# A change to a kernel

A Trainium2 kernel in Tile. Each change is traced through the code before it is run; then its result is given, and at the end why.

## The inputs

From the reference program:

~~~python
D_MODEL = 1024
BATCH = 1
SEQ = 1024
DEPTH = 1
SSM_GROUP = 16
SSM_GROUPS = D_MODEL // 32
SSM_WIDTH = SSM_GROUP * SSM_GROUPS
SSM_STATE = 64
DT_MIN = 1e-3
DT_MAX = 1e-1
FOX_HEAD_DIM = 64
FOX_HEADS = D_MODEL // 128
FOX_WIDTH = FOX_HEADS * FOX_HEAD_DIM
Q_BLOCK = 128
MEM_LEN = 256
MEM_HEADS = 4
MEM_HEAD_DIM = 128
MEM_WIDTH = MEM_HEADS * MEM_HEAD_DIM
FFN_HIDDEN = -(-8 * D_MODEL // (3 * 256)) * 256
N_BRANCHES = 2
RMS_EPS = 1e-6
SPLIT_Q = SSM_WIDTH
SPLIT_K = SPLIT_Q + FOX_WIDTH
SPLIT_V = SPLIT_K + FOX_WIDTH
SPLIT_F = SPLIT_V + FOX_WIDTH
SPLIT_G = SPLIT_F + FOX_HEADS
IN_WIDTH = SPLIT_G + N_BRANCHES * D_MODEL
kernel_name = "hybrid_s5_fox_gated_block"
~~~

The reference program's inputs, by name, type and shape:

~~~text
x: float32 [1, 1024, 1024]
mem: float32 [1, 256, 1024]
norm_mix: float32 [1, 1024]
w_in: float32 [1, 1024, 4104]
b_forget: float32 [1, 8]
lam_re: float32 [1, 32, 64]
lam_im: float32 [1, 32, 64]
log_dt: float32 [1, 32]
b_re: float32 [1, 32, 64, 16]
b_im: float32 [1, 32, 64, 16]
c_re: float32 [1, 32, 16, 64]
c_im: float32 [1, 32, 16, 64]
d_skip: float32 [1, 512]
w_glu: float32 [1, 512, 2048]
w_fox_o: float32 [1, 512, 1024]
w_mix_out: float32 [1, 1024, 1024]
norm_mem_q: float32 [1, 1024]
norm_mem_kv: float32 [1, 1024]
w_mem_q: float32 [1, 1024, 512]
w_mem_kv: float32 [1, 1024, 1024]
w_mem_o: float32 [1, 512, 1024]
norm_ffn: float32 [1, 1024]
w_ffn_in: float32 [1, 1024, 5632]
w_ffn_out: float32 [1, 2816, 1024]
norm_final: float32 [1024]
~~~

## The kernel

This version passes the check below. Parts that the changes do not touch are left out, as marked.

~~~python
from collections import namedtuple
from contextlib import ExitStack
import concourse.bass as bass
import concourse.tile as tile
from concourse import mybir
from concourse.masks import make_identity
from concourse._compat import with_exitstack
F32 = mybir.dt.float32
F32R = mybir.dt.float32r
I32 = mybir.dt.int32
BF16 = mybir.dt.bfloat16
AF = mybir.ActivationFunctionType
# ... lines 13 to 16 left out
P = 128
D = 1024
L = 1024
# ... lines 20 to 22 left out
DH = 64
ML = 256
MH = 4
FH = 2816
EPS = 1e-6
SLOT = 1040
WSLOT = 1088
# ... lines 30 to 38 stand in the diff
Fm Fn G D0 D1 D2 F0 F1 D3 F2 F3 X24 Qm Qn R-1 Tm0 Tm1 Tm2 Tm3 Em0 Em1 W0 Em2 Em3 X6 W1 K0 D4 W2 K1 Q0 M D5 W3 j0 Q1 R0 k0 F4 K2 Q2 j1 W4 k1 S0v K3 F5 Q3 R1 j2 S1v W5 k2 V0 D6 j3 S2v k3 V1 S3v F6 | F7 D7 L T00 E00 T01 E01 T02 E02 T03 E03 W6 Q4 Q5 R2
T04 E04 T05 E05 V2 D8 T06 E06 T07 E07 W7 V3 S4v S5v W8 v D9 U00 Q6 Q7 R3 S6v S7v W9 Da u00
T10 E10 T11 E11 U10 Wa T12 E12 T13 E13 Db u10 T14 E14 U20 Wb T15 E15 T16 E16 T17 E17 u20 U30 P0 u30 P1 U01 P2 u01 U11 u11 P3 U21 P4 u21 U31 P5 u31
"""
EXTRA = (5, 8, 8, 10, 11, 11, 14, 15, 15, 17, 18, 18, 21, 22, 22, 24, 24, 25, 25, 28, 29, 29, 31)
MAGIC = 12582912.0
RSQRT_BITS = 1597463007.0
# ... lines 46 to 52 left out
MULT = [*range(1, 9), *range(0, 128, 8), *range(0, 1024, 128)]
# ... lines 54 to 62 left out
class Act:
    def __init__(self, pool, tag, bufs, nk, n, kg=2, name="a", lazy=False):
        self.kg, self.width = kg, D // kg
        def mk(s, k, h):
            return pool.tile([P, D], F32R, tag=tag, bufs=bufs, name=f"{name}{s}{k}_{h}") \
                .rearrange("p (k c) -> p k c", k=kg)
        def half(h):
            for k in range(nk // kg):
                for s, t in (("h", self.hi), ("l", self.lo)):
                    t[k][h] = mk(s, k, h)
        n_h = n // self.width
        self.hi, self.lo = [[[None] * n_h for _ in range(nk // kg)] for _ in range(2)]
        self.half = half
# ... lines 76 to 87 left out
def weave(main, side, lead=0):
    n, m, done = len(main) - lead, len(side), 0
    for i, f in enumerate(main):
# ... lines 91 to 95 left out
class Shared:
    def __init__(self, pool):
        self.pool = pool
    def tmp(self, name, dt=F32):
        return self.pool.tile([P, D], dt, tag="tmp", bufs=6, name=name)
    def half(self, name, dt=F32):
        return self.pool.tile([P, 512], dt, tag="half", bufs=8, name=name)
class Block:
    BANKS = {"mm": 3, "sc": 2, "pv": 2, "misc": 1}
    def __init__(self, ctx, tc):
        self.tc, self.nc = tc, tc.nc
        nc = self.nc
        self.V, self.A, self.G, self.T, self.S = nc.vector, nc.scalar, nc.gpsimd, nc.tensor, nc.sync
        self.const = ctx.enter_context(tc.tile_pool(name="const", bufs=1))
        self.small = ctx.enter_context(tc.tile_pool(name="small", bufs=3))
        self.wpool = ctx.enter_context(tc.tile_pool(name="wpool", bufs=4))
        self.dram = ctx.enter_context(tc.tile_pool(name="dram", bufs=1, space=DRAM))
# ... lines 113 to 119 left out
    def bank(self, tag=None):
        if tag is None:
            self.nbank = (self.nbank + 1) % 5
            tag = ("mm", "sc", "mm", "sc", "mm")[self.nbank]
        return self.psum.tile([P, 512], F32, tag=tag, bufs=self.BANKS[tag], name=tag)
    def wload(self, src, pool_lo=False):
        cols = src.shape[-1]
        raw = self.wpool.tile([P, SLOT], F32, tag="raw", bufs=2, name="raw")
        self.S.dma_start(raw[:, :cols], src)
        hi = self.wpool.tile([P, WSLOT], F32R, tag="whi", name="whi")
        lo = self.wpool.tile([P, WSLOT], F32R, tag="wlo", name="wlo")
        self.split(hi[:, :cols], lo[:, :cols], raw[:, :cols], pool_lo)
        return hi, lo
    def wblock(self, src, nk, pool_lo=False):
        n = src.shape[-1]
        return tuple(t[:, :n].rearrange("p (k c) -> p k c", k=nk) for t in self.wload(src, pool_lo))
    def mm3(self, ps, lh, ll, rh, rl, first, last):
        T = self.T
        T.matmul(ps, lh, rh, start=first, stop=False)
        T.matmul(ps, lh, rl, start=False, stop=False)
        T.matmul(ps, ll, rh, start=False, stop=last)
    def gemm_t(self, ps, wh, wl, act, h, nk, k0=0):
        for k in range(nk):
            rh, rl = act.rhs(k, h)
            self.mm3(ps, wh[:, k0 + k, :], wl[:, k0 + k, :], rh, rl, k == 0, k == nk - 1)
    def split(self, hi, lo, src, pool_lo=False):
        self.A.copy(hi, src)
        (self.G if pool_lo else self.V).tensor_sub(lo, src, f32(hi))
    def rstd(self, src):
        ss = self.small.tile([P, 2], F32, name="ss")
        for i in range(2):
            self.A.activation(self.junk, src[:, 512 * i:512 * i + 512], AF.Square, scale=1.0 / 32, accum_out=ss[:, i:i + 1])
        return self.rsqrt(ss, parts=2)
    def rsqrt(self, ms, parts=1):
        G, n = self.G, ms.shape[-1] // parts
# ... lines 155 to 159 left out
        G.tensor_tensor(out=r, in0=v, in1=self.mhalf[:, 0:n], op=ALU.pow)
        G.tensor_tensor(out=t, in0=r, in1=r, op=ALU.mult)
        G.tensor_tensor(out=t, in0=t, in1=v, op=ALU.mult)
        G.tensor_scalar(out=t, in0=t, scalar1=-0.5, scalar2=1.5, op0=ALU.mult, op1=ALU.add)
        G.tensor_tensor(out=r, in0=t, in1=r, op=ALU.mult)
        return r
    def rsqrt_dve(self, a, b):
        V = self.V
        v, m, ri = [self.small.tile([P, 1], dt, name=s) for s, dt in (("fv", F32), ("fm", F32), ("fr", I32))]
        r = f32(ri)
        V.tensor_scalar(out=v, in0=a, scalar1=b, scalar2=None, op0=ALU.add)
        V.tensor_scalar(out=ri, in0=v.bitcast(I32), scalar1=-0.5, scalar2=RSQRT_BITS, op0=ALU.mult, op1=ALU.add)
        V.tensor_scalar(out=m, in0=v, scalar1=-0.5, scalar2=None, op0=ALU.mult)
        for _ in range(3):
# ... lines 174 to 176 left out
    def bcast_gain(self, pool, g):
        gb = pool.tile([P, D], F32, tag="gbc", bufs=1, name="gbc")
        self.S.dma_start(gb, g.partition_broadcast(P))
        return gb
    def norm_scale(self, xs, src, r, gb, pool=False):
# ... lines 182 to 187 left out
        ps = self.bank(bank)
# ... lines 189 to 199 left out
        ps = self.bank("misc")
        one = self.ident.bitcast(BF16)
        for _ in range(n):
            self.T.matmul(ps[:, :2 * P], one[:, :P], one, start=True, stop=True)
    def exp_parts(self, tile_, X):
        V = self.V
        xc, k, r, p = [tile_(s) for s in ("xc", "k", "r", "p")]
        V.tensor_scalar(out=xc, in0=X, scalar1=-87.0, scalar2=88.0, op0=ALU.max, op1=ALU.min)
        V.tensor_scalar(out=k, in0=xc, scalar1=INV_LN2, scalar2=MAGIC, op0=ALU.mult, op1=ALU.add)
        V.tensor_scalar(out=k, in0=k, scalar1=-MAGIC, scalar2=None, op0=ALU.add)
        V.scalar_tensor_tensor(out=r, in0=k, scalar=-LN2_HI, in1=xc, op0=ALU.mult, op1=ALU.add)
        V.scalar_tensor_tensor(out=r, in0=k, scalar=-LN2_LO, in1=r, op0=ALU.mult, op1=ALU.add)
        V.tensor_scalar(out=p, in0=r, scalar1=EXP_C[0], scalar2=None, op0=ALU.mult)
# ... lines 213 to 215 left out
        V.tensor_scalar(out=ib, in0=k, scalar1=127.0, scalar2=8388608.0, op0=ALU.add, op1=ALU.mult)
        return p, f32(ib)
    def sincos(self, pool, tmp_pool, X, n, tag):
        V = self.V
# ... lines 220 to 222 left out
        V.tensor_scalar(out=k, in0=X, scalar1=INV_2PI, scalar2=MAGIC, op0=ALU.mult, op1=ALU.add)
        V.tensor_scalar(out=k, in0=k, scalar1=-MAGIC, scalar2=None, op0=ALU.add)
        V.scalar_tensor_tensor(out=h, in0=k, scalar=-TWO_PI_1, in1=X, op0=ALU.mult, op1=ALU.add)
        V.scalar_tensor_tensor(out=h, in0=k, scalar=-TWO_PI_2, in1=h, op0=ALU.mult, op1=ALU.add)
        V.scalar_tensor_tensor(out=h, in0=k, scalar=-TWO_PI_3, in1=h, op0=ALU.mult, op1=ALU.add)
        V.tensor_scalar(out=h, in0=h, scalar1=0.5, scalar2=None, op0=ALU.mult)
        V.tensor_mul(h2, h, h)
        V.tensor_scalar(out=s, in0=h2, scalar1=SIN_C[0], scalar2=None, op0=ALU.mult)
        for a in SIN_C[1:]:
            V.scalar_tensor_tensor(out=s, in0=s, scalar=a, in1=h2, op0=ALU.add, op1=ALU.mult)
        V.scalar_tensor_tensor(out=s, in0=s, scalar=1.0, in1=h, op0=ALU.add, op1=ALU.mult)
        V.tensor_scalar(out=c, in0=h2, scalar1=COS_C[0], scalar2=None, op0=ALU.mult)
        for a in COS_C[1:]:
            V.scalar_tensor_tensor(out=c, in0=c, scalar=a, in1=h2, op0=ALU.add, op1=ALU.mult)
        sn, cs = tl("sn"), tl("cs")
        V.scalar_tensor_tensor(out=sn, in0=c, scalar=1.0, in1=s, op0=ALU.add, op1=ALU.mult)
        V.tensor_scalar(out=sn, in0=sn, scalar1=2.0, scalar2=None, op0=ALU.mult)
        V.tensor_mul(cs, s, s)
        V.tensor_scalar(out=cs, in0=cs, scalar1=-2.0, scalar2=1.0, op0=ALU.mult, op1=ALU.add)
        return sn, cs, s
@with_exitstack
def hybrid_block_kernel(ctx: ExitStack, tc: tile.TileContext, x, mem, norm_in, w_u, w_qk, w_v, w_gate, b_forget,
                        ssm_par, w_glu, w_fox_o, w_mix_out, norm_mem_q, w_mem_q, w_mem_kv, w_mem_o,
                        norm_ffn, w_ffn_in, w_ffn_out, norm_final, out):
    B = Block(ctx, tc)
    nc, V, A, G, T, S = B.nc, B.V, B.A, B.G, B.T, B.S
# ... lines 249 to 255 left out
    gate_d = B.dram.tile([2 * D, L], F32, name="gate_d")
# ... lines 257 to 262 left out
    big = ctx.enter_context(tc.tile_pool(name="big", bufs=16))
    uT = Act(big, "big", 16, 8, L, name="u")
    with tc.tile_pool(name="ssm", bufs=1) as sp:
        s5 = S5(B, sp, ssm_par)
        with tc.tile_pool(name="xin", bufs=1) as xp:
            stage_in(B, xp, s5, x, mem, norm_in, w_u, w_mem_kv, uT, u_d, kv_d)
        with tc.tile_pool(name="qp", bufs=1, reuse_waits="tile") as qp:
            stage_ssm(B, s5, qp, uT, w_gate, gate_d, u_d, y_d, yo_d, w_ffn_in, f_d)
    sh = Shared(ctx.enter_context(tc.tile_pool(name="sh", bufs=1, reuse_waits="tile")))
    glu = Glu(B, sh, big, yo_d, w_glu, gate_d)
    with tc.tile_pool(name="fox", bufs=1, reuse_waits="tile") as fp:
        Fox(B, fp, sh, uT, w_qk, w_v, b_forget[0], cum_d, rd_d, att_d).run(
            glu, mix_sums(B, sh, w_mix_out, ms_d))
    with tc.tile_pool(name="st2", bufs=1, reuse_waits="tile") as s2:
        stage_tail(B, big, s2, sh, xt, glu, att_d, gate_d, kv_d, w_fox_o, w_mix_out, ms_d, f_d, norm_mem_q, w_mem_q,
                   w_mem_o, norm_ffn[0], w_ffn_in, w_ffn_out, norm_final, out)
def stage_in(B, xp, s5, x, mem, norm_in, w_u, w_mem_kv, uT, u_d, kv_d):
    V, A, T, S, small = B.V, B.A, B.T, B.S, B.small
    junk = xp.tile([P, D], BF16, name="junk")
    mT = Act(xp, "mT", 4, 8, ML, kg=4, name="m")
    tiles, ss, rs, raw, w, ps, us, kv = {}, {}, {}, {}, {}, {}, [], []
    names = {"m": -2, "n": -1, **{str(t): t for t in range(NT)}}
    gain = xp.tile([P, 16], F32, name="gain")
    def fetch(t):
        tiles[t] = xp.tile([P, D], F32, tag="xt", bufs=8, name="xt")
        S.dma_start(tiles[t], mem[(t + 2) * P:(t + 3) * P, :] if t < 0 else x[t * P:(t + 1) * P, :])
# ... lines 289 to 299 left out
    def scale(t, on):
# ... lines 301 to 328 left out
    def wget(i):
        raw[i] = xp.tile([P, D], F32, tag="raw", bufs=2, name="rawx") if i % 4 > 1 else \
            B.wpool.tile([P, SLOT], F32, tag="raw", bufs=2, name="raw")[:, :D]
        S.dma_start(raw[i], w_mem_kv[i] if i < 8 else w_u[i - 8])
    def wsplit(i, pool):
        hl = [B.wpool.tile([P, WSLOT], F32R, tag=t_, name=t_)[:, :D] for t_ in ("whi", "wlo")]
# ... lines 335 to 348 left out
    def keys_out(h):
        if not kv:
            kv.extend(xp.tile([P, D], F32R, tag="kv", bufs=4, name="kv") for _ in range(4))
        cs = slice(h * ML, (h + 1) * ML)
# ... lines 353 to 372 left out
    def ssm_in(q, h):
        ps["u", q, h] = B.bank("mm")
        B.gemm_t(ps["u", q, h], *w[8 + q], uT, h, 8)
    def ssm_out(q, h):
# ... lines 377 to 379 left out
        A.copy(uv[:, :, 64 * h:64 * h + 64], ps.pop(("u", q, h)).rearrange("p (c t) -> p t c", t=8))
# ... lines 381 to 383 left out
    half = lambda a: (-1 if a[0] == "m" else int(a[0]), int(a[1]))
    acts = {"F": lambda a: fetch(names[a]), "G": lambda a: S.dma_start(gain, norm_in), "Q": lambda a: square(names[a]),
            "R": lambda a: root(int(a)), "M": lambda a: spread(), "S": lambda a: scale(names[a[0]], a[1:]),
            "T": lambda a: turn(*half(a)), "E": lambda a: evac(*half(a)),
# ... lines 388 to 390 left out
            "u": lambda a: ssm_out(int(a[0]), int(a[1])), "L": lambda a: s5.load(),
            "P": lambda a: next(prep, None), "X": lambda a: B.warm(int(a))}
    def take(steps):
        for step in steps.split():
            acts[step[0]](step[1:])
    first, rest = ORDER_IN.split("|")
    A.activation(junk[:, 0:2], B.mhalf, AF.Square)
    with B.tc.manual_schedule():
        take(first)
    B.tc.no_sync_barrier()
    take(rest)
def ffn_operands(B, pool, w_ffn_in, f_d, j):
    V, S = B.V, B.S
    r = {}
    def fetch():
        for i in range(2):
            r[i] = pool.tile([P, D], F32, name=f"fr{i}")
            S.dma_start(r[i], w_ffn_in[j, i])
    def put(n, src):
        st = pool.tile([P, D], F32R, tag="fst", bufs=2, name="fst")
        B.split(st[:, :512], st[:, 512:], src)
# ... lines 412 to 417 left out
    return [fetch] + [lambda n=n: step(n) for n in (1, 2, 3, 5, 6, 4, 7)]
def y_operands(B, pool, y_d, yo_d, p):
    V, S = B.V, B.S
    r = {}
    def fetch():
        for h in range(2):
            r[h] = pool.tile([P, D], F32, name=f"fr{h}")
            for q in range(2):
                S.dma_start(r[h][:, 512 * q:512 * q + 512].rearrange("p (t c) -> p t c", t=4),
                            y_d[2 * p + q, 4 * h:4 * h + 4].rearrange("t m g c -> (m g) t c"))
    def put(n, src):
        st = pool.tile([P, D], F32R, tag="fst", bufs=2, name="fst")
        B.split(st[:, :512], st[:, 512:], src)
# ... lines 431 to 443 left out
    return [fetch] + [lambda n=n: step(n) for n in (1, 2, 5, 7, 6, 3)]
def stage_ssm(B, s5, qp, uT, w_gate, gate_d, u_d, y_d, yo_d, w_ffn_in, f_d):
    A, S = B.A, B.S
    s5.qp = qp
    w, gs = {}, {}
    def gate(j, h):
        if h == 0:
            w[j] = B.wblock(w_gate[j], 8)
        ps = B.bank()
        B.gemm_t(ps, *w[j], uT, h, 8)
        if h == 0:
            gs[j] = qp.tile([P, D], F32, tag="gs", bufs=2, name="gs")
        done = A.activation(by_step(gs[j], h), columns_of(ps), AF.Sigmoid).ins
        if h == 1:
            A.dma_start(gate_d[j * P:(j + 1) * P, :], gs.pop(j))
        return done
    gates = [lambda j=j, h=h: gate(j, h) for j in range(16) for h in range(2)]
    s5.weights(0)
    todo = {}
    for q in range(4):
        todo[4 + 7 * q] = [lambda q=q: s5.turn_weights(q)]
        todo[5 + 7 * q] = [lambda q=q: s5.states(q, u_d)] + ([lambda q=q: s5.weights(q + 1)] if q < 3 else [])
        todo[9 + 7 * q] = [lambda q=q: s5.out(q), lambda q=q: s5.store(q, y_d)]
# ... lines 467 to 469 left out
    for i, f in enumerate(gates):
        for g in todo.get(i, []):
            g()
        if i in EXTRA:
            with B.tc.issue_after(done):
                for _ in range(EXTRA.count(i)):
                    extra.pop(0)()
# ... lines 477 to 479 left out
def mix_sums(B, sh, w_mix_out, ms_d):
    w = {}
    def fetch(p):
        w[p] = sh.tmp("wm1"), sh.tmp("wm2")
        for i in range(2):
            B.S.dma_start(w[p][i], w_mix_out[2 * p + i])
    def sums(p, part):
        w1, w2 = w[p]
        b11, b12, b21, b22 = w1[:, :512], w1[:, 512:], w2[:, :512], w2[:, 512:]
        for n, o, i in ((5, b11, b12), (7, b12, b22), (6, b22, b11), (4, b21, b22))[2 * part:2 * part + 2]:
            B.V.tensor_add(o, o, i)
            B.S.dma_start(ms_d[n, p // 2][:, 512 * (p % 2):512 * (p % 2) + 512], o)
    return [[lambda p=p: fetch(p) for p in range(4)], [lambda p=p, i=i: sums(p, i) for p in range(4) for i in range(2)]]
def stage_tail(B, big, s2, sh, x, glu, att_d, gate_d, kv_d, w_fox_o, w_mix_out, ms_d, f_d, g_cols, w_mem_q, w_mem_o, g_ffn,
               w_ffn_in, w_ffn_out, g_fin, out):
    nc, V, A, G, T, S, small, ident = B.nc, B.V, B.A, B.G, B.T, B.S, B.small, B.ident
    NS2 = 16
    def bslot(dt=F32, name="b"):
        return big.tile([P, D], dt, tag="big", name=name)
    def slot(dt=F32, name="t"):
        return s2.tile([P, D], dt, tag="t", bufs=NS2, name=name)
    tmp = sh.tmp
    def load(src, name):
        t_ = sh.half(name)
        S.dma_start(t_, src)
# ... lines 505 to 534 stand in the diff
        def op(n):
            src = {1: a11, 2: a12, 5: a21, 6: a11, 3: a12, 4: a22}.get(n)
            if n == 7:
                src = sh.half("m7")
                V.tensor_sub(src, a11, a21)
            elif n == 5:
                V.tensor_sub(a21, a22, a21)
            elif n == 6:
                V.scalar_tensor_tensor(out=a11, in0=a21, scalar=-1.0, in1=a11, op0=ALU.mult, op1=ALU.subtract)
            elif n == 3:
                V.scalar_tensor_tensor(out=a12, in0=a11, scalar=-1.0, in1=a12, op0=ALU.mult, op1=ALU.subtract)
            late = p == 1 or p == 2 and n not in (3, 4)
            t_ = (bslot if late else slot)(F32R, "mo")
            ops[n, p] = t_[:, :512], t_[:, 512:]
            B.split(*ops[n, p], src)
        return [(i, p, lambda n=n: op(n)) for i, n in enumerate((1, 2, 7, 5, 6, 3, 4))]
    def drain(n):
# ... lines 552 to 591 stand in the diff
    msets = [[B.bank(t_) for t_ in tags] for tags in (("mm", "mm", "mm", "sc"), ("misc", "pv", "pv", "sc"))]
    wm = {}
    def residual(t):
        H[t] = bslot(name=f"h{t}")
        S.dma_start(H[t], x[t])
    def mix_weights(n):
        for q in range(2):
            raw = B.wpool.tile([P, SLOT], F32, tag="raw", bufs=2, name="raw")[:, :D]
            if n > 3:
                S.dma_start(raw, ms_d[n, q])
            else:
                for i in range(2):
                    S.dma_start(raw[:, 512 * i:512 * i + 512],
                                w_mix_out[2 * (2 * q + i) + (n > 1)][:, 512 * (n > 2):512 * (n > 2) + 512])
            hl = [B.wpool.tile([P, WSLOT], F32R, tag=t_, name=t_)[:, :D] for t_ in ("whi", "wlo")]
            B.split(*hl, raw)
            for i in range(2):
                wm[n, 2 * q + i] = [t_[:, 512 * i:512 * i + 512] for t_ in hl]
    def mix(n, p, i):
        hi, lo = ops[n, p]
        wh, wl = wm[n, p]
        ps = msets[n in (2, 7, 4)][i]
        gi = slice(i * P, (i + 1) * P)
        for k, (l_, r_) in enumerate(((hi, wh), (hi, wl), (lo, wh))):
# ... lines 616 to 621 left out
        V.tensor_tensor(out=h, in0=h, in1=msets[n in (2, 7, 4)][i], op=op)
# ... lines 623 to 625 left out
    def norm_rows(t):
        xs = xss[t] = bslot(name="xs")
        V.tensor_scalar(out=xs, in0=H[t], scalar1=B.rstd(H[t]), scalar2=None, op0=ALU.mult)
    def norm_cols(half, k):
        ps = B.bank(("misc", "pv", "pv")[k % 3])
        for i in range(4):
            T.transpose(ps[:, i * P:(i + 1) * P], xss[4 * half + i][:, k * P:(k + 1) * P], ident)
        g = gcol[:, k:k + 1]
        hi, lo = u2.rhs(k, half)
        A.activation(hi, ps, AF.Copy, scale=g)
        V.scalar_tensor_tensor(out=lo, in0=ps, scalar=g, in1=f32(hi), op0=ALU.mult, op1=ALU.subtract)
    mix_weights(1)
    drain(2)
# ... lines 639 to 641 left out
    for m, n in enumerate(MORDER[:5]):
        for p in range(4):
            for i in range(4):
                mix(n, p, i)
            drain(3)
# ... lines 647 to 652 left out
    u2.half(0)
    steps = [(n, i) for n in (4, 3) for i in range(4)]
    for m, (n, i) in enumerate(steps):
# ... lines 656 to 663 left out
        if m % 4 == 3:
            wq += [B.wblock(w_mem_q[h], 8) for h in range(len(wq), len(wq) + 2)]
    u2.half(1)
    qT = Act(big, "big", 16, 4, L, name="mq")
    def mem_q(h, hf):
        ps = B.bank()
        B.gemm_t(ps, *wq[h], u2, hf, 8)
        B.split(*qT.rhs(h, hf), ps)
# ... lines 672 to 679 left out
    kth, ktl, vh, vl = [slot(F32R, "kv") for _ in range(4)]
    gf = B.bcast_gain(s2, g_ffn)
    sc = float(DH * 2) ** -0.5
    pts, oT, pes = {}, {}, {}
    def mem_scores(hf, b, tt):
        t = 4 * hf + tt
        pe = sh.half("pe")
        mx = small.tile([P, 2], F32, name="mx")
        sm = small.tile([P, 2], F32, name="sm")
        ps = B.bank("mm")
# ... lines 690 to 694 left out
        V.tensor_reduce(out=mx, in_=ps.rearrange("p (h k) -> p h k", h=2), axis=AX.X, op=ALU.max)
        V.tensor_scalar(out=mx, in0=mx, scalar1=-sc, scalar2=None, op0=ALU.mult)
        for i in range(2):
            A.activation(pe[:, i * ML:(i + 1) * ML], ps[:, i * ML:(i + 1) * ML], AF.Exp, bias=mx[:, i:i + 1],
                         scale=sc, accum_out=sm[:, i:i + 1])
        V.reciprocal(sm, sm)
        pev = pe.rearrange("p (h k) -> p h k", h=2)
        G.tensor_tensor(out=pev, in0=pev, in1=sm.unsqueeze(2).to_broadcast([P, 2, ML]), op=ALU.mult)
        pes[hf, b, tt] = pe
    def mem_turn(hf, b, tt):
        pe = pes.pop((hf, b, tt))
        if tt == 0:
            pts[b] = [(tmp("pth", F32R), tmp("ptl", F32R)) for _ in range(2)]
        pt = B.bank("misc")
        for i in range(4):
            T.transpose(pt[:, i * P:(i + 1) * P], pe[:, i * P:(i + 1) * P], ident)
        for i in range(2):
            hi, lo = [p_.rearrange("p (k c) -> p k c", k=2)[:, :, tt * P:(tt + 1) * P] for p_ in pts[b][i]]
            B.split(hi, lo, pt[:, 2 * i * P:2 * (i + 1) * P].rearrange("p (k c) -> p k c", k=2))
    def mem_values(hf, b):
        if b == 0:
            oT[hf] = [[(bslot if hf else slot)(F32R, n) for _ in range(2)] for n in ("oh", "ol")]
        oh, ol = oT[hf]
        for i in range(2):
            ps = B.bank("pv")
            for kt in range(2):
                cs = slice(kt * 512 + (2 * b + i) * P, kt * 512 + (2 * b + i + 1) * P)
                ks = slice(512 * kt, 512 * kt + 512)
                B.mm3(ps, vh[:, cs], vl[:, cs], pts[b][i][0][:, ks], pts[b][i][1][:, ks], kt == 0, kt == 1)
            B.split(oh[b][:, i * 512:(i + 1) * 512], ol[b][:, i * 512:(i + 1) * 512], ps)
# ... lines 725 to 734 left out
    steps = [(hf, b, tt) for hf in range(2) for b in range(2) for tt in range(4)]
# ... lines 736 to 771 left out
        ps = [B.turn(xs, b, ("misc", "pv")[b]) for b in range(2)]
# ... lines 773 to 786 left out
        V.scalar_tensor_tensor(out=a12, in0=a11, scalar=-1.0, in1=a12, op0=ALU.mult, op1=ALU.subtract)
# ... lines 788 to 797 left out
    raws, wts, ev = {}, {}, {}
    def w_fetch(j):
        raws[j] = B.wpool.tile([P, SLOT], F32, tag="raw", bufs=2, name="raw")[:, :D], tmp("rawb")
# ... lines 801 to 807 left out
    def ring(tag):
        return lambda dt, name: B.wpool.tile([P, WSLOT], dt, tag=tag, name=tag)[:, :D]
    def wpair():
        return [B.wpool.tile([P, WSLOT], F32R, tag=t_, name=t_)[:, :D] for t_ in ("whi", "wlo")]
# ... lines 812 to 862 left out
        V.scalar_tensor_tensor(out=c1, in0=c1, scalar=-1.0, in1=b3, op0=ALU.mult, op1=ALU.subtract)
# ... lines 864 to 867 left out
        V.scalar_tensor_tensor(out=g[:, :512], in0=b1, scalar=-1.0, in1=a0, op0=ALU.mult, op1=ALU.mult)
# ... lines 869 to 879 left out
    def gated(p):
        ge, go = gs.pop(2 * p), gs.pop(2 * p + 1)
        a11, a21, a12, a22 = ge[:, :512], ge[:, 512:], go[:, :512], go[:, 512:]
        s24, s3 = slot(name="s24"), sh.half("s3")
        for n, a_ in ((1, a11), (2, a12), (4, a22)):
            S.dma_start(c_d[n, p], a_)
        V.tensor_sub(s3, a11, a21)
        V.tensor_sub(a21, a22, a21)
        V.scalar_tensor_tensor(out=s24[:, :512], in0=a21, scalar=-1.0, in1=a11, op0=ALU.mult, op1=ALU.subtract)
        V.scalar_tensor_tensor(out=s24[:, 512:], in0=s24[:, :512], scalar=-1.0, in1=a12, op0=ALU.mult,
                               op1=ALU.subtract)
        for n, a_ in ((7, s3), (5, a21), (6, s24[:, :512]), (3, s24[:, 512:])):
            S.dma_start(c_d[n, p], a_)
# ... lines 893 to 935 left out
    for j in range(2, NF):
# ... lines 937 to 945 left out
        if j % 2:
            out_fetch(j // 2, f.ins)
        else:
            gated(j // 2 - 1)
# ... lines 950 to 954 left out
    def o_get(m):
        n, p = seq[m]
        r_ = slot(name="or")
# ... lines 958 to 964 left out
        hl = wpair() if m < 4 else (bslot(F32R, "oh"), bslot(F32R, "ol"))
        B.split(*hl, r_)
        ops[m] = hl
    def o_mm(m, i):
        n, p = seq[m]
        hi, lo = ops[m]
        ps = sets[n in (2, 7, 4)][i]
        gi = slice(i * P, (i + 1) * P)
        for k, (l_, r_) in enumerate(((hi, hi), (hi, lo), (lo, hi))):
# ... lines 974 to 979 left out
        V.tensor_tensor(out=h, in0=h, in1=sets[n in (2, 7, 4)][i], op=op)
    def square(t, c):
        return A.activation(B.junk, Hf[t][:, 512 * c:512 * c + 512], AF.Square, scale=1.0 / 32,
                     accum_out=ssq[:, 2 * t + c:2 * t + c + 1])
    def finish(t):
        r = B.rsqrt(ssq[:, 2 * t:2 * t + 2], parts=2)
        for c in range(2):
            cs = slice(512 * c, 512 * c + 512)
# ... lines 988 to 992 left out
    sets = [[B.bank(t_) for t_ in ("sc", "sc", "misc", "mm")]]
# ... lines 994 to 998 left out
    gated(NP - 1)
    out_sums(NP - 1, 1)
    gfin = B.bcast_gain(s2, g_fin)
    sets.append([B.bank(t_) for t_ in ("mm", "mm", "pv", "pv")])
    for m, (n, p) in enumerate(seq):
# ... lines 1004 to 1009 left out
        if n < 3 and p in (2, 4, 6, 8):
            t = 4 * (n - 1) + p // 2 - 1
            Hf[t] = slot(name="hf")
# ... lines 1013 to 1021 left out
    h0, h1 = slice(0, 512), slice(512, D)
    rs, hg = {}, {}
    for i in range(2):
        raw = B.wpool.tile([P, SLOT], F32, tag="raw", bufs=2, name="hg")
        hg[2 * i], hg[2 * i + 1] = raw[:, h0], raw[:, h1]
    def gained(t, out_, cs):
        V.tensor_mul(out_, Hf[t][:, cs], gfin[:, cs])
    def scaled(t, on, cs):
        src = Hf[t][:, cs] if cs is h0 else hg[t]
        if on is A:
            A.activation(Hf[t][:, cs], src, AF.Copy, scale=rs[t])
        else:
            V.tensor_scalar(out=Hf[t][:, cs], in0=src, scalar1=rs[t], scalar2=None, op0=ALU.mult)
    def store(t, cs, q=S):
# ... lines 1036 to 1046 left out
    V.tensor_scalar(out=part, in0=ssq[:, 6:7], scalar1=EPS, scalar2=None, op0=ALU.add)
    with B.tc.manual_schedule():
# ... lines 1049 to 1056 left out
        store(0, slice(0, D))
# ... lines 1058 to 1060 left out
        store(1, slice(0, D))
# ... lines 1062 to 1064 left out
        store(2, slice(0, D))
        rs[3] = B.rsqrt_dve(part, ssq[:, 7:8])
        scaled(3, V, h1)
        store(3, h1)
        scaled(3, A, h0)
        store(3, h0, A)
# ... lines 1071 to 1087 stand in the diff
        for i, n in enumerate(names):
            self.w[j, n] = [t[:, 256 * i:256 * i + 256].rearrange("p (k c) -> p k c", k=2) for t in pair]
    def sums(self, j):
        G = self.B.G
# ... lines 1092 to 1097 stand in the diff
        wh, wl = self.w.pop((j, n))
        for k in range(2):
            hi, lo = self.y[n, k]
            for i, (l_, r_) in enumerate(((wh, hi), (wh, lo), (wl, hi))):
                self.B.T.matmul(ps, l_[:, k, :], r_, start=first and k == 0 and i == 0, stop=k == 1 and i == 2,
                                skip_group_check=True)
    def steps(self, j):
        B, ev = self.B, self.ev
# ... lines 1106 to 1112 stand in the diff
            b2 = B.bank("mm" if j < 3 else "sc")
            self.prod(j, 2, b2, True)
            B.V.tensor_add(self.out[j][:, :512], self.out[j][:, :512], b2)
        def p6():
            self.prod(j, 6, ev[j, 1], False)
            B.A.copy(self.out[j][:, 512:], ev[j, 1])
        def p7():
            ev[j, 3] = B.bank("mm" if early else "pv")
            self.prod(j, 7, ev[j, 3], True)
        def p5():
            if early:
                t = self.sh.tmp("gv")
                self.val[j] = t[:, :512], t[:, 512:]
            else:
                self.val[j] = [self.sh.half("gv") for _ in range(2)]
            v = self.val[j][1]
            self.prod(j, 5, ev[j, 1], False)
            B.A.copy(v, ev[j, 1])
# ... lines 1131 to 1150 stand in the diff
    def load(self):
        raw = self.sp.tile([P, 1584 + len(MULT)], F32, name="par")
        self.B.S.dma_start(raw, self.raw)
        v3 = lambda o: raw[:, o:o + 256].rearrange("p (j n) -> p j n", j=16)
        self.par = raw[:, 0:48]
        self.cT, self.braw = [v3(48), v3(304)], [v3(560), v3(816)]
        self.dm = raw[:, 1072:1584].rearrange("p (g m) -> p g m", g=GRP)
        self.mult = raw[:, 1584:]
    def prepare(self, xp):
        B, sp, cT, bb, par = self.B, self.sp, self.cT, self.braw, self.par
        V, A, G = B.V, B.A, B.G
# ... lines 1162 to 1166 left out
        V.scalar_tensor_tensor(out=dt, in0=p_, scalar=1.0, in1=s_, op0=ALU.add, op1=ALU.mult)
# ... lines 1168 to 1177 left out
        V.scalar_tensor_tensor(out=R.rearrange("p j k -> p (j k)"), in0=p_, scalar=1.0, in1=s_, op0=ALU.add, op1=ALU.mult)
        p1, s1 = [t_.rearrange("p (j k) -> p j k", j=16)[:, :, 0] for t_ in (p_, s_)]
        em = pt("em", [16])
        V.scalar_tensor_tensor(out=em, in0=s1, scalar=-1.0, in1=s1, op0=ALU.add, op1=ALU.bypass)
# ... lines 1182 to 1185 left out
        sn, cs, sh = [t_.rearrange("p (j k) -> p j k", j=16)
# ... lines 1187 to 1192 left out
        for t_, tr in zip(self.la, (cs, sn)):
            V.tensor_mul(t_, R, tr[:, :, 0:8])
        for t_, s2 in zip(self.ld, self.la):
# ... lines 1196 to 1200 left out
        V.tensor_mul(t1, sh[:, :, 0], sh[:, :, 0])
# ... lines 1202 to 1234 left out
    def slot(self, name, bufs=1):
        return self.qp.tile([P, D], F32, tag=name, bufs=bufs, name=name)
    def weights(self, q):
        B, t2 = self.B, self.t2
        V, A, G = B.V, B.A, B.G
        j4 = slice(4 * q, 4 * q + 4)
# ... lines 1241 to 1253 left out
        Gm = self.slot("Gm", 2)
# ... lines 1255 to 1257 left out
        for o in range(2):
            G.tensor_tensor(out=gv[0], in0=bpow(self.la[0], 8), in1=bvec(self.cT[o], 8), op=ALU.mult)
            G.tensor_tensor(out=gv[1], in0=bpow(self.la[1], 8), in1=bvec(self.cT[1 - o], 8), op=ALU.mult)
            for two in range(2):
                h = slice(64 * two, 64 * two + 64)
# ... lines 1263 to 1282 left out
    def turn_weights(self, q):
        B = self.B
        V, A, G, T, S = B.V, B.A, B.G, B.T, B.S
# ... lines 1286 to 1305 left out
    def states(self, q, u_d):
        B, t2 = self.B, self.t2
        V, A, G, T, S = B.V, B.A, B.G, B.T, B.S
# ... lines 1309 to 1360 left out
class Fox:
# ... lines 1362 to 1364 left out
    def values_of_v(self, fetches, sums):
# ... lines 1366 to 1379 left out
        for b, (c0, n) in ((1, (256, 264)), (0, (0, 256))):
            for t in range(NT):
# ... lines 1382 to 1397 left out
                if i in (1, 2, 3, 4, 10, 12, 13, 14):
                    if i < 8:
                        sums.pop(0)()
                    else:
                        with B.tc.issue_after(self.logged):
                            sums.pop(0)()
                if i in (3, 5):
                    fetches[2 + i // 5]()
    def log_forget(self):
        B, fp, V, S = self.B, self.fp, self.B.V, self.B.S
        bfb = self.bfb
        both = self.sh.half("logf"), self.sh.half("logf")
        tmp = [t_[:, 64 * i:64 * i + 64] for t_ in both for i in range(8)]
        xl, ax, ee, s_, s2 = tmp[:5]
        V.tensor_tensor(out=xl.rearrange("p (t h) -> p t h", t=NT), in0=self.fl,
# ... lines 1413 to 1415 left out
        pp, sc = B.exp_parts(lambda s: tmp[5 + "xc k r p ib".split().index(s)], ax)
        V.scalar_tensor_tensor(out=ee, in0=pp, scalar=1.0, in1=sc, op0=ALU.add, op1=ALU.mult)
# ... lines 1418 to 1426 left out
        self.logged = V.scalar_tensor_tensor(out=xl, in0=ee, scalar=-2.0, in1=xl, op0=ALU.mult, op1=ALU.add).ins
        self.logf = xl
    def cumulate(self):
        B, fp, xl = self.B, self.fp, self.logf
        V, A, G, T, S = B.V, B.A, B.G, B.T, B.S
        cum = fp.tile([NH, L], F32, tag="num", name="cum")
        ones8 = self.sh.half("ones8")[0:NH]
        G.memset(ones8, 1.0)
        for b in range(2):
            ps = B.bank(("misc", "pv")[b])
# ... lines 1437 to 1443 left out
        for b in range(2):
            cs = slice(512 * b, 512 * b + 512)
# ... lines 1446 to 1448 left out
    def setup(self):
        fp, G = self.fp, self.B.G
        self.hb = [[self.sh.tmp("hb", F32R) if i == 0 else fp.tile([P, L], F32R, name=f"hb{s}") for s in range(4)]
# ... lines 1452 to 1465 left out
    def project(self, h):
# ... lines 1467 to 1469 left out
        def load():
            raw = B.wpool.tile([P, SLOT], F32, tag="raw", bufs=2, name="raw")[:, :D]
            S.dma_start(raw, self.w_qk[h])
            wh = B.wpool.tile([P, WSLOT], F32R, tag="whi", name="whi")[:, :D]
            wl = B.wpool.tile([P, WSLOT], F32R, tag="wlo", name="wlo")[:, :D]
            B.split(wh, wl, raw)
            self.pj[h] = [t.rearrange("p (k c) -> p k c", k=8) for t in (wh, wl)]
        def part(hf, k):
            if k == 0:
                self.pj[h, hf] = B.bank("mm")
# ... lines 1480 to 1482 left out
        def evac(hf):
            cs = slice(512 * hf, 512 * hf + 512)
            S.dma_start(f32(K1[64:66, cs]), self.cum_d[h][:, cs])
            S.dma_start(f32(Q1[66:68, cs]), self.cum_d[h][:, cs])
            ps = self.pj.pop((h, hf))
            A.activation(Q1[0:64, cs], ps[0:64, :], AF.Copy, scale=0.125)
# ... lines 1489 to 1492 left out
            A.activation(Q2[0:64, cs], ps[0:64, :], AF.Copy, scale=0.125)
            A.copy(K2[64:128, cs], ps[64:128, :])
        return Projection(load, [lambda hf=hf, k=k: part(hf, k) for hf in range(2) for k in range(8)],
                          [lambda: evac(0), lambda: evac(1)])
    def row_max(self, h):
        B = self.B
        K1, K2, Q1, Q2 = self.hb[h % 2]
        def unit(qb, b):
# ... lines 1501 to 1505 left out
            ps = B.bank("misc" if qb%2 else "mm")
            B.T.matmul(ps[:, :n], Q1[0:68, qb * P:(qb + 1) * P], K1[0:68, 512 * b:512 * b + n], start=True, stop=True)
            if b == qb // 4:
                B.V.tensor_tensor_reduce(out=B.junk[:, :n], in0=ps[:, :n], in1=self.tri[:, 512 - n:512], scale=1.0,
# ... lines 1510 to 1513 left out
    def max_row(self, h):
        B = self.B
        mc = self.mc.pop(h)
        B.V.tensor_tensor(out=mc[:, 0, :], in0=mc[:, 0, :], in1=mc[:, 1, :], op=ALU.max)
        pm = B.bank("misc")
# ... lines 1519 to 1522 left out
    def scores(self, h, qc, kt):
        B, fp = self.B, self.fp
        V, A, G, T = B.V, B.A, B.G, B.T
        K1, K2, Q1, Q2 = self.hb[h % 2]
        off = max(0, kt * P - 512 * qc)
        q = slice(512 * qc + off, 512 * qc + 512)
        k = slice(kt * P, (kt + 1) * P)
        ps = B.bank("sc")
        T.matmul(ps[:, off:], K1[0:69, k], Q1[0:69, q], start=True, stop=False)
        T.matmul(ps[:, off:], K2[:, k], Q2[:, q], start=False, stop=True)
        if kt * P >= 512 * qc:
            V.tensor_add(ps[:, off:off + P], ps[:, off:off + P], self.trk)
# ... lines 1535 to 1541 stand in the diff
        else:
            A.copy(ph[:, off:], pf[:, off:])
            V.tensor_sub(pl[:, off:], pf[:, off:], f32(ph[:, off:]))
        self.hi_todo.append((h, qc, kt, off, ph, pl))
    def values_hi(self):
        u = h, qc, kt, off, ph, pl = self.hi_todo.pop(0)
        self.lo_todo.append(u)
        if kt == 0:
            if qc == 0:
                self.num[h] = self.fp.tile([65, L], F32, tag="num", name="num")
            self.pvs[h, qc] = self.B.bank("pv")
        ps = self.pvs[h, qc]
        va, vl = self.vh[kt // 2][:, kt % 2, h, :], self.vl[kt // 2][:, kt % 2, h * DH:(h + 1) * DH]
        self.B.T.matmul(ps[0:65, off:], va, ph[:, off:], start=kt == 0, stop=False)
        self.B.T.matmul(ps[0:64, off:], vl, ph[:, off:], start=False, stop=False)
    def values_lo(self):
        h, qc, kt, off, ph, pl = self.lo_todo.pop(0)
        ps = self.pvs[h, qc]
        last = kt == 4 * qc + 3
        self.B.T.matmul(ps[0:65, off:], self.vh[kt // 2][:, kt % 2, h, :], pl[:, off:], start=False, stop=last)
# ... lines 1562 to 1565 left out
    def finish(self, h):
        B, S = self.B, self.B.S
        num = self.num.pop(h)
# ... lines 1569 to 1573 left out
        self.spread[h] = S.dma_start(rb, self.rd_d[h].partition_broadcast(64)).ins
# ... lines 1575 to 1577 left out
        B.split(hi, lo, num[0:64, :])
        for i, a in enumerate((hi, lo)):
            S.dma_start(self.att_d[i, h * DH:(h + 1) * DH, :], f32(a))
    def run(self, glu, extra):
        B, fp, S = self.B, self.fp, self.B.S
        self.values_of_v(*extra)
        self.setup()
        def load_y(n):
# ... lines 1586 to 1591 stand in the diff
            pro[h].load()
        for f in pro[0].parts[:8] + pro[0].evac[:1] + pro[0].parts[8:] + pro[0].evac[1:]:
            f()
        for f in pro[1].parts[:8] + pro[1].evac[:1]:
            f()
        weave(pro[1].parts[8:], self.row_max(0))
# ... lines 1598 to 1600 left out
        for h in range(NH):
            side = {i: [] for i in range(12)}
            late = h == NH - 2
            if late:
                for i, f in enumerate(pro[h + 1].parts[8:]):
                    side[i // 2].append(f)
                side[3].append(pro[h + 1].evac[1])
            if h + 1 < NH:
                for i, f in enumerate(self.row_max(h + 1)):
                    side[(RSLOT_LATE if late else RSLOT)[i]].append(f)
                side[9].append(lambda: self.max_row(h + 1))
            if h + 2 < NH:
                n = 8 if h + 3 == NH else 16
                for i, f in enumerate(pro[h + 2].parts[:n]):
# ... lines 1615 to 1617 left out
                    side[11].append(pro[h + 2].evac[1])
            if h + 3 < NH:
                side[5].append(pro[h + 3].load)
            if late:
                for i, n in YLATE:
                    side[i].append(lambda n=n: load_y(n))
                side[GSLOT[0]].append(lambda: glu.load(0))
# ... lines 1625 to 1632 stand in the diff
            for i, u in enumerate(units):
                self.scores(h, *u)
                for f in side[i]:
                    f()
                if len(self.hi_todo) > 2:
                    self.values_hi()
# ... lines 1639 to 1644 left out
def _laid_out(inputs):
# ... lines 1646 to 1655 left out
    glu = f["w_glu"][0].reshape(4, 8, 16, 2 * D).transpose(0, 2, 1, 3)[[0, 2, 1, 3]].reshape(512, 2 * D)
    pair = lambda a: a.reshape(16, 2 * 64).T
# ... lines 1658 to 1661 left out
    par = np.concatenate([pair(f["lam_re"][0]), pair(f["lam_im"][0]), np.repeat(f["log_dt"][0].reshape(16, 2), 64, axis=1).T,
# ... lines 1663 to 1667 left out
    out = {
# ... lines 1669 to 1675 left out
        "w_glu": np.concatenate([columns(glu[:, D:], P), columns(glu[:, :D], P)], axis=2),
        "w_fox_o": columns(f["w_fox_o"][0], 2 * P),
# ... lines 1678 to 1688 left out
def kernel(**inputs):
# ... lines 1690 to 1699 left out
    for i, (shape, dtype) in enumerate(_OUTS):
# ... lines 1701 to 1707 left out
~~~

## The check

Each version is built for the chip and then run in the instruction-level simulator with its race detector on. The run must end, and the outputs must be finite and agree with the reference within bounds. A version can fail by a data race, a semaphore race, a deadlock, NaN or inf, wrong values, a read of memory that it has not written, or a refusal by the build. The simulator fills memory that was never written with NaN and refuses most reads of bytes that still belong to an earlier tile. Tile gives a tile its slot at its first write; tiles of one tag take their slots in the order in which the code first writes them, while other ready work may be reordered; a deadlock over slots is found when the kernel is built.

## Change 1, to the kernel above

~~~diff
--- before.py
+++ after.py
@@ -30,9 +30,10 @@
 NEG = -1.0e30
 PSLOT = (0, 0, 1, 2, 3, 3, 4, 5, 5, 6, 7, 8, 9, 10, 10, 11)
 RSLOT = (0, 1, 2, 3, 4, 4, 5, 5, 6, 6, 7, 7)
-YLATE = ((0, 1), (2, 2), (4, 6), (6, 7))
-YLAST = ((0, 5), (1, 3), (2, 4))
-GSLOT = (6, 0, 1, 4, 7, 11)
+YLATE = ((0, 1), (1, 2), (3, 6), (5, 7), (8, 5), (10, 3))
+YLAST = ((0, 4),)
+GSLOT = (6, 0, 1, 3, 4, 6, 7, 8)
+GATE_POOL = True
 POOL_LO = True
 RSLOT_LATE = (0, 1, 2, 3, 4, 4, 5, 5, 6, 6, 7, 7)
 ORDER_IN = """
@@ -505,30 +506,31 @@
         return t_
     fox, sgs, ops, todo = {}, {}, {}, []
     aT = Act(s2, "t", NS2, 4, L, name="at")
-    for k in range(4):
+    fraw, gbs = {}, {}
+    def att_load(k):
         for h in range(2):
             for i, dst in enumerate(aT.rhs(k, h)):
                 S.dma_start(f32(dst), att_d[i, k * P:(k + 1) * P, 512 * h:512 * h + 512])
-    def fox_weights(p):
-        if p > 2:
-            fox[p] = B.wblock(w_fox_o[p], 4)
-            return
-        raw = B.wpool.tile([P, SLOT], F32, tag="raw", bufs=2, name="raw")[:, :D]
-        S.dma_start(raw, w_fox_o[p])
-        pair = [bslot(F32R, "wf") for _ in range(2)]
-        B.split(*pair, raw)
+    def fox_fetch(p):
+        fraw[p] = B.wpool.tile([P, SLOT], F32, tag="raw", bufs=2, name="raw")[:, :D]
+        S.dma_start(fraw[p], w_fox_o[p])
+    def fox_split(p):
+        pair = [bslot(F32R, "wf") for _ in range(2)] if p < 3 else \
+            [B.wpool.tile([P, WSLOT], F32R, tag=tag, name=tag)[:, :D] for tag in ("whi", "wlo")]
+        B.split(*pair, fraw.pop(p))
         fox[p] = [t_.rearrange("p (k c) -> p k c", k=4) for t_ in pair]
-    def fox_part(j):
+    def fox_gates(j):
+        gbs[j] = [load(gate_d[D + j * P:D + (j + 1) * P, 512 * h:512 * h + 512], "gb") for h in range(2)]
+    def fox_half(j, h):
         fh, fl = fox[j // 2]
         o = (j % 2) * P
-        sg = sgs[j] = glu.out.pop(j)
-        for h in range(2):
-            cs = slice(512 * h, 512 * h + 512)
-            po = B.bank(("misc", "sc")[h])
-            B.gemm_t(po, fh[:, :, o:o + P], fl[:, :, o:o + P], aT, h, 4)
-            gb = load(gate_d[D + j * P:D + (j + 1) * P, cs], "gb")
-            V.tensor_mul(gb, gb, po)
-            V.tensor_add(sg[:, cs], sg[:, cs], gb)
+        if h == 0:
+            sgs[j] = glu.out.pop(j)
+        po = B.bank(("misc", "sc")[h])
+        B.gemm_t(po, fh[:, :, o:o + P], fl[:, :, o:o + P], aT, h, 4)
+        gb = gbs[j][h]
+        V.tensor_mul(gb, gb, po)
+        V.tensor_add(sgs[j][:, 512 * h:512 * h + 512], sgs[j][:, 512 * h:512 * h + 512], gb)
     def operands(p):
         e, o = sgs.pop(2 * p), sgs.pop(2 * p + 1)
         a11, a21, a12, a22 = e[:, 512:], e[:, :512], o[:, 512:], o[:, :512]
@@ -552,40 +554,81 @@
         for f in todo[:n]:
             f[2]()
         del todo[:n]
-    later = [[], [], glu.steps(2)[2:]] + [glu.steps(j) for j in range(3, 8)]
-    for j in range(2, 8):
-        if j < 7:
-            glu.load(j + 1)
-        for f in later[j][-5:-2]:
-            f()
-        if j == 2:
-            glu.gate(0)
-            glu.gate(1)
-        drain(2)
-        if j < 7:
-            for f in later[j + 1][:2]:
-                f()
-            glu.sums(j + 1)
-        for f in later[j][-2:]:
-            f()
-        glu.gate(j)
-        drain(2)
-        if j == 2:
-            fox_weights(0)
-        if j > 2:
-            fox_part(j - 3)
-            if j % 2 == 0:
-                fox_weights(j // 2 - 1)
-                todo.extend(operands((j - 3) // 2))
-            drain(4)
-    for j in range(5, 8):
-        if j == 5:
-            fox_weights(3)
-        fox_part(j)
-        if j % 2:
-            todo.extend(operands(j // 2))
-            todo.sort(key=lambda f: f[:2])
-        drain(j - 4)
+    steps = {j: glu.steps(j) for j in range(3, 8)}
+    steps[2] = glu.tail
+    def products():
+        glu.fetch(3)
+        for j in range(3):
+            glu.gates(j)
+        glu.rest(2)
+        for k in range(4):
+            att_load(k)
+        for j in range(2, 8):
+            p6, p7, p5, p3, p4 = steps[j][-5:]
+            if j < 7:
+                glu.split(j + 1, (1, 2, None, 3))
+            p6()
+            if j > 2:
+                glu.gated(j - 1)
+                glu.gates(j)
+            else:
+                fox_fetch(0)
+                fox_split(0)
+            p7()
+            p5()
+            if j == 2:
+                for i in range(2):
+                    glu.gate(i)
+                    for h in range(2):
+                        glu.gate_value(i, h)
+            glu.gate_value(j, 1)
+            if j < 7:
+                glu.sums(j + 1)
+                for f in steps[j + 1][:2]:
+                    f()
+            if j == 2:
+                for i in range(2):
+                    glu.gated(i)
+            drain(1)
+            if j > 2:
+                fox_gates(j - 3)
+            p3()
+            p4()
+            glu.gate_value(j, 0)
+            drain(1)
+            if j < 7:
+                glu.rest(j + 1)
+            if j < 6:
+                glu.fetch(j + 2)
+            if j > 2:
+                fox_half(j - 3, 0)
+                glu.gate(j)
+                drain(1)
+                fox_half(j - 3, 1)
+                if j % 2 == 0:
+                    if j == 4:
+                        todo.extend(operands(0))
+                    fox_fetch(j // 2 - 1)
+                    fox_split(j // 2 - 1)
+                drain(1)
+            else:
+                glu.gate(j)
+        glu.gated(7)
+        todo.extend(operands(1))
+        fox_fetch(3)
+        fox_split(3)
+        for j in range(5, 8):
+            fox_gates(j)
+            for h in range(2):
+                fox_half(j, h)
+                drain(1)
+            if j % 2:
+                todo.extend(operands(j // 2))
+                todo.sort(key=lambda f: f[:2])
+    glu.spare = lambda: slot(name="sg")
+    with B.tc.manual_schedule():
+        products()
+    B.tc.no_sync_barrier()
     MORDER = (1, 2, 6, 7, 5, 4, 3)
     H = {}
     u2 = Act(s2, "t", NS2, 8, L, name="u2", lazy=True)
@@ -1071,17 +1114,22 @@
 class Glu:
     def __init__(self, B, sh, big, yo_d, w_glu, gate_d):
         self.B, self.sh, self.big, self.yo_d, self.w_glu, self.gate_d = B, sh, big, yo_d, w_glu, gate_d
-        self.y, self.w, self.raw, self.ev, self.out, self.val = {}, {}, {}, {}, {}, {}
+        self.y, self.w, self.raw, self.ev, self.out, self.val, self.ga = {}, {}, {}, {}, {}, {}, {}
     def load_y(self, n):
         for p in range(2):
             t = self.big.tile([P, D], F32R, tag="big", name="yo")
             self.B.S.dma_start(f32(t), self.yo_d[p, n])
             self.y[n, p] = t[:, :512], t[:, 512:]
     def load(self, j):
-        B = self.B
-        raw = self.raw[j] = B.wpool.tile([P, SLOT], F32, tag="raw", bufs=2, name="raw")[:, :D]
-        B.S.dma_start(raw, self.w_glu[j])
+        self.fetch(j)
         self.split(j, (1, 2, None, 3))
+    def fetch(self, j):
+        self.raw[j] = self.B.wpool.tile([P, SLOT], F32, tag="raw", bufs=2, name="raw")[:, :D]
+        self.B.S.dma_start(self.raw[j], self.w_glu[j])
+    def gates(self, j):
+        self.ga[j] = [self.sh.half("ga") for _ in range(2)]
+        for h, ga in enumerate(self.ga[j]):
+            self.B.S.dma_start(ga, self.gate_d[j * P:(j + 1) * P, 512 * h:512 * h + 512])
     def split(self, j, names, pool_lo=False):
         pair = [self.B.wpool.tile([P, WSLOT], F32R, tag=t, name=t)[:, :D] for t in ("whi", "wlo")]
         self.B.split(*pair, self.raw[j], pool_lo)
@@ -1092,6 +1140,7 @@
         b11, b21, b12, b22 = [self.raw[j][:, 256 * i:256 * i + 256] for i in range(4)]
         for d, a in ((b21, b22), (b11, b12), (b12, b22), (b21, b11), (b22, b11)):
             G.tensor_add(d, d, a)
+    def rest(self, j):
         self.split(j, (5, 4, 7, 6), POOL_LO)
         del self.raw[j]
     def prod(self, j, n, ps, first):
@@ -1106,7 +1155,7 @@
         early = j < 2
         def p1():
             ev[j, 1] = B.bank("mm")
-            self.out[j] = self.sh.tmp("sg")
+            self.out[j] = self.spare() if j == 6 else self.sh.tmp("sg")
             self.prod(j, 1, ev[j, 1], True)
             B.A.copy(self.out[j][:, :512], ev[j, 1])
         def p2():
@@ -1131,20 +1180,20 @@
             B.V.scalar_tensor_tensor(out=v, in0=v, scalar=-1.0, in1=ev[j, 3], op0=ALU.mult, op1=ALU.subtract)
         def p3():
             self.prod(j, 3, ev[j, 1], False)
-            B.A.activation(self.val[j][0], ev.pop((j, 1)), AF.Copy, scale=-1.0)
+            self.mark = B.A.activation(self.val[j][0], ev.pop((j, 1)), AF.Copy, scale=-1.0).ins
         def p4():
             self.prod(j, 4, ev[j, 3], False)
             B.V.tensor_add(self.out[j][:, 512:], self.out[j][:, 512:], ev.pop((j, 3)))
         return [p1, p2, p6, p7, p5, p3, p4]
+    def gate_value(self, j, h):
+        v = self.val[j][h]
+        self.B.G.tensor_mul(v, v, self.ga[j][h])
     def gate(self, j):
-        B, g = self.B, self.out[j]
-        B.A.activation(g, g, AF.Sigmoid)
+        self.B.A.activation(self.out[j], self.out[j], AF.Sigmoid)
+    def gated(self, j):
         for h, v in enumerate(self.val.pop(j)):
             cs = slice(512 * h, 512 * h + 512)
-            ga = self.sh.half("ga")
-            B.S.dma_start(ga, self.gate_d[j * P:(j + 1) * P, cs])
-            B.G.tensor_mul(v, v, ga)
-            B.V.tensor_mul(g[:, cs], g[:, cs], v)
+            self.B.V.tensor_mul(self.out[j][:, cs], self.out[j][:, cs], v)
 class S5:
     def __init__(self, B, sp, par):
         self.B, self.sp, self.raw = B, sp, par
@@ -1535,7 +1584,7 @@
         ph = self.sh.half("ph", F32R)
         pl = fp.tile([P, 512], F32R, tag="pl", bufs=4, name="pl")
         pf = self.sh.half("pf")
-        A.activation(pf[:, off:], ps[:, off:], AF.Exp)
+        self.exp = A.activation(pf[:, off:], ps[:, off:], AF.Exp).ins
         if (qc, kt) in ((0, 2), (1, 0), (1, 2), (1, 4)):
             V.tensor_copy(ph[:, off:], pf[:, off:])
             G.tensor_sub(pl[:, off:], pf[:, off:], f32(ph[:, off:]))
@@ -1586,6 +1635,7 @@
             with B.tc.issue_after(self.spread[NH - 4]):
                 glu.load_y(n)
         g0, g1, g2 = [glu.steps(j) for j in range(3)]
+        glu.tail = g2
         filler = g0[:5] + g1[:2] + g0[5:] + g1[2:5] + g2[:2] + g1[5:]
         pro = [self.project(h) for h in range(NH)]
         for h in range(3):
@@ -1625,8 +1675,8 @@
             if h == NH - 1:
                 for i, n in YLAST:
                     side[i].append(lambda n=n: load_y(n))
-                for i, f in zip(GSLOT[1:], (lambda: glu.sums(0), lambda: glu.load(1), lambda: glu.sums(1),
-                                            lambda: glu.load(2), lambda: glu.sums(2))):
+                for i, f in zip(GSLOT[1:], (lambda: glu.sums(0), lambda: glu.rest(0), lambda: glu.load(1), lambda: glu.sums(1),
+                                            lambda: glu.rest(1), lambda: glu.load(2), lambda: glu.sums(2))):
                     side[i].append(f)
                 for i, f in enumerate(filler):
                     side[i * 12 // len(filler)].append(f)
~~~

### Trace

**1. Hunks in order.**
- Constants: `YLATE`, `YLAST` and `GSLOT` move the y loads and gated-unit steps to other slots. `GATE_POOL` is new.
- `stage_tail`, first part: `fox_weights`/`fox_part` become `fox_fetch`/`fox_split`/`fox_gates`/`fox_half` (tags `raw`, `big`, `whi`/`wlo`, `half`; banks `misc`/`sc`).
- `stage_tail`, second part: the loop becomes `products()` inside `manual_schedule()`, with new `drain` counts, followed by `no_sync_barrier()`.
- `Glu`: `load` splits into `fetch` plus `split`, `sums` into `sums` plus `rest`, and `gate` into `gates`/`gate_value`/`gate`/`gated`. `out[6]` moves from `tmp` to `self.spare()` (tag `t`).
- `Fox`: `self.exp` keeps an instruction, `glu.tail = g2`, and `rest(0)`/`rest(1)` join the side lists.

**2. Are the y loads and weights written before their first use?** `YLATE` loads n = 1, 2, 6, 7, 5, 3 and `YLAST` loads 4: seven values, each once. `GSLOT[1:]` is (0, 1, 3, 4, 6, 7, 8), seven entries for seven lambdas, so `zip` drops none. `filler` has 16 steps at slots 0,0,1,2,3,3,4,5,6,6,7,8,9,9,10,11.
- `p6` of 0 lands at slot 1, where `rest(0)` is appended before it.
- `p1` of 1 lands at slot 3, after `load(1)` at slot 3.
- `p6` of 1 lands at slot 6, after `rest(1)` at slot 6.
- `p1` of 2 lands at slot 9, after `load(2)` at slot 7.

`rest(2)` runs in `products()` before `p6` of 2. This closes.

**3. Ring `raw`, 2 slots.** `fetch(3)` comes while `raw[2]` is live, which makes two. `rest(2)` then frees `raw[2]`, so `fox_fetch(0)` at j=2 has a slot, and `fox_split(0)` reads it at once. In each later trip `rest(j + 1)` precedes `fetch(j + 2)`, and `fox_fetch` follows with one other raw live. `sums(j+1)` works in place on raw before `rest`. This closes.

**4. Rings `whi`/`wlo`, 4 slots.** At trip j the live pairs are both of j (names 1,2,3 and 5,4,7,6) and the first of j+1. The second of j+1 is made by `rest(j + 1)`, after `p3` and `p4` have consumed both pairs of j. There are never more than four. The last `fox_split(3)` adds one pair when the glu pairs are finished. This closes.

**5. Tag `half`, 8 slots.** `gates(0..2)` makes 6. `p5` of 2 first writes `val[2][1]`, the 7th. `gate_value(0, ...)` and `gate_value(1, ...)` free four. At j=3 `gated(2)` precedes `gates(3)`, leaving 2 live. Then `gv` adds two, `gb` two and `m7` one, at most 7. This closes.

**6. PSUM banks.** `ev[j,1]` (`mm`) lives until `p3`, and `p1` of j+1 takes a second `mm` before that; three exist. `ev[j,3]` takes one `pv`, and `b2` takes `sc` for j ≥ 3 and is consumed at once. This closes.

**7. Tag `big`, 16 slots.** Seven y values of two tiles make 14, and `fox_split(0)` makes 16. `fox_split(1)` at j=4 follows `fox_half(1, 1)`, the last read of `fox[0]`. `fox_split(2)` at j=6 follows `fox_half(3, 1)`. The `big` operand tiles come only from p=1 and p=2, which start after the loop, when all y reads are past. This closes.

**8. Tag `t`, 16 slots.** `aT` holds 8 (two groups, two halves, hi and lo), `operands(0)` up to 7, and `spare` 1, for 16. The p=3 operands start after the last `fox_half` has released `aT`. This closes inside `products()`.

**9. Tag `tmp`, `bufs=6`: do the gate outputs fit?** Live early in `products()`: `out[0]`, `val[0]`, `out[1]`, `val[1]`, `out[2]`; the even-head `hb` tiles belong to finished work.
- j=2: `steps[3][:2]` writes `out[3]`, the sixth. Then `gated(0)` and `gated(1)` free `val[0]` and `val[1]`.
- j=3: `out[4]`, leaving `out[0..4]`, five live.
- j=4: `out[5]`, leaving `out[0..5]`, six live.
- j=5: `out[6]` goes to `spare`, so `tmp` is still six.
- j=6: `steps[7][:2]` runs `p1` of 7, and since 7 is not 6 it takes `self.sh.tmp("sg")`.

The question is whether any of `out[0..5]` has been released before that `p1`.

**10. Drain count up to `p1` of 7.** `todo` stays empty until `if j == 4: todo.extend(operands(0))`, late in trip 4. A trip with j > 2 has four `drain(1)` calls: after `sums` and `steps[j + 1][:2]`, after `gate_value(j, 0)`, between the two `fox_half` calls, and at the end. Trip 4 has only the last one after the extension, so 1 item. Trip 5 adds 4, giving 5 of 7. In trip 6 the first `drain(1)` stands after `steps[7][:2]`. So only five items, n = 1, 2, 7, 5, 6, come before `p1` of 7.

**11. What do the two remaining items read?** In `operands(0)`, `e` is `out[0]` and `o` is `out[1]`, with `a11 = e[:, 512:]`, `a12 = o[:, 512:]` and `a22 = o[:, :512]`. Item n = 3 runs `V.scalar_tensor_tensor(out=a12, in0=a11, ..., in1=a12, ...)`, reading both tiles, and its split reads `a12`. Item n = 4 splits `a22`. So `out[0]` is in use until n = 3 and `out[1]` until n = 4. `out[2]` and `out[3]` wait for `operands(1)`, extended only after the loop. `out[4]` and `out[5]` wait for `operands(2)`, later still. All six slots are held.

**12. Does the old order show the same shortage?** It drained 4 at j=4 and 2 in j=5 before `steps[6][:2]`, so items 1, 2, 7, 5, 6, 3 were done and `out[0]` was free exactly when `out[6]` needed it. One more `drain(2)` finished the rest before `out[7]`. The counts agree with six slots there. The new version moves `out[6]` away but is one drain short for `out[7]`.

**13. Can the wait resolve?** `p1` of 7 does `B.A.copy(self.out[j][:, :512], ev[j, 1])`, the first write of the seventh tile, so it waits for `out[0]`. `p2` then does `B.V.tensor_add` on `out[7]`, so VectorE waits for the copy. The n = 3 operation that would release `out[0]` is on the same VectorE, later in the code. The Trainium skill's PSUM page says the VectorE and ScalarE queues are strict FIFO. `with B.tc.manual_schedule()` presumably fixes the written order; its definition is not printed. With that order the cycle is: copy, release of `out[0]`, n = 3 on VectorE, `p2`'s add, copy.

**14. Remaining places.** `gate_value` runs `G.tensor_mul` on SBUF tiles only, legal on GpSimd. `gated(7)` after the loop follows `gate(7)`. The 15 items left afterwards are sorted, and `drain(2)` yields `ops[1, 3]` and `ops[2, 3]` before the mix reads them.

**15. Weighing.** The other rings and orders close. The seventh `tmp` tile has no slot, and its release stands behind its own consumer in the written order. The only relief would be a scheduler free to move n = 3 ahead, which the manual block appears to exclude. The forecast is a slot deadlock found at build.

Verdict before the run: it deadlocks (chance of passing: 7 in 100).

### Result

The version deadlocked.

~~~text
DeadlockException: Deadlock detected!
Tile sg_6315 (needed by I-6322, InstTensorCopy from kernel.py::1160) is waiting for a slot of tag 'tmp' of pool 'sh' (bufs=6); all of that tag's slots are held by sg_5438, sg_5543, sg_5693, sg_5868, sg_5951, sg_6064.
If the tiles on a line above must be live at the same time, raise bufs= for their tag or give some of them another tag.
  line 1753, in kernel: with _tile.TileContext(nc) as tc:
~~~

## Trying a fix

Steps 9 to 11 found it: `sg_6315` is `out[7]`, first written by `p1`'s copy at line 1160, and the six holders are `out[0..5]`. A repair must run item n = 3 before trip 6. Draining two at each trip's end does so without a slot.

~~~diff
--- before.py
+++ after.py
@@ -611,5 +611,5 @@
                     fox_fetch(j // 2 - 1)
                     fox_split(j // 2 - 1)
-                drain(1)
+                drain(2)
             else:
                 glu.gate(j)
~~~

Trip 4 now drains two items and trip 5 five, so all seven items of `operands(0)` precede `p1` of 7, and both `out[0]` and `out[1]` are free. Tag `t` still peaks at 8 + 7 + 1 = 16, only earlier, and `m7` fits in `half`. After the loop `todo` is the same as before. The remaining risk is a second fault behind this one, in the left-out mix lines or in the last trips, which the build had not reached. Chance of passing: 82 in 100.

The patched version passed the check.

The run confirms that earlier drains end the deadlock; the patched version was not run on a chip. It cures the fault for the check and keeps the rest of the change. "A repair must run item n = 3 before trip 6" is too strong: before `p1` of 7 is enough, so a drain placed in trip 6 ahead of `steps[j + 1][:2]` is another place, and the message names more slots or another tag as further ways. The items n = 3 and n = 4 are now written in trip 5, which gives up their later placement.

## Why change 1 failed

The deciding rule stands in the check's terms and in the message: one tile more than a tag has slots waits at its first write for a release. At least one such release must not stand, in the order that is kept, behind that write or behind an instruction that waits for it. That `manual_schedule()` keeps the written order is inferred, since its definition is not printed. Before the change, the larger drains protected these lines: they had finished every item of `operands(0)` before `out[7]` was written.

On a chip. The build stops while the instructions are being ordered, so no program exists and nothing reaches a chip.

The trace in hindsight. Steps 9 to 12 decided it: the slot count, the five items and the two items still due all recount.

Step 3 is false in "In each later trip `rest(j + 1)` precedes `fetch(j + 2)`, and `fox_fetch` follows with one other raw live": of the later trips, `fox_fetch` runs only in 4 and 6, and in trip 6 no `fetch` runs and `rest(7)` has deleted the last raw, so none is live. The ring still fits.

Step 13 guessed that `manual_schedule()` keeps the written order; the result agrees with that, so step 15's possible relief did not occur. The message does not print the VectorE part of the cycle. Step 9 took the `hb` tiles as released; the holder list settles that.

To carry over. When a Tile change reorders work or thins deferred drains, above all inside a manual schedule, recount each tag's live tiles at every first write, counting which drained items have really run by then.
